# A change to a kernel

A Trainium2 kernel in raw Bass. Each change is traced through the code before it is run; then its result is given, and at the end why.

## The inputs

From the reference program:

~~~python
D_MODEL = 1024
BATCH = 1
SEQ = 512
DEPTH = 2
CONF_WIDTH = 512
CONF_KERNEL = 31
SC_WIDTH = 512
SC_KERNEL = 3
MLA_HEADS = 8
QK_NOPE = 64
QK_ROPE = 32
V_HEAD = 64
Q_LORA = 384
KV_LORA = 256
MLA_WIDTH = MLA_HEADS * V_HEAD
ROPE_THETA = 10000.0
Q_BLOCK = 128
N_BRANCH = 3
LN_EPS = 1e-5
RMS_EPS = 1e-6
DEEPNORM_ALPHA = (2 * DEPTH) ** 0.25
DEEPNORM_BETA = (8 * DEPTH) ** -0.25
ADA_SCALE = 0.5
IN_SIZES = (2 * CONF_WIDTH, CONF_WIDTH, 3 * SC_WIDTH, SC_WIDTH, Q_LORA, KV_LORA, QK_ROPE, MLA_WIDTH, N_BRANCH * D_MODEL)
D_IN = 2 * CONF_WIDTH + CONF_WIDTH + 3 * SC_WIDTH + SC_WIDTH + Q_LORA + KV_LORA + QK_ROPE + MLA_WIDTH + N_BRANCH * D_MODEL
CTX_LEN = 256
GRID_W = 64
N_MIXERS = 2
EXPAND = 2
D_INNER = EXPAND * D_MODEL
MLSTM_HEADS = 4
MLSTM_HEAD_DIM = D_INNER // MLSTM_HEADS
CHUNK = 64
CONV_K = 3
FOURIER_GROUPS = 8
FOURIER_GROUP_DIM = D_INNER // FOURIER_GROUPS
N_MLSTM_LAYERS = (DEPTH + 1) // 2
N_FOURIER_LAYERS = DEPTH // 2
EPS = 1e-6
H = MLSTM_HEADS
def setup_inputs(seed=0):
    out = dict(first_inputs(seed))
    for name, value in second_inputs(seed + 1).items():
        if name != "x":
            out[name + "_2"] = value
    return out
def setup_inputs(seed=0):
    import zlib
    import numpy as np
    out = dict(_drawn_inputs(seed))
    spreads = {}
    factors = {'b_ada': 8.0,
     'conv_a_w': 2.808,
     'conv_a_b': 8.0,
     'ln_a_g': 8.0,
     'ln_a_b': 8.0,
     'q_norm_g': 8.0,
     'kv_norm_g': 8.0,
     'w_uq': 8.0,
     'w_ukv': 4.372,
     'w_c_out': 4.558,
     'm_conv_b_2': 3.446,
     'm_b_i_2': 8.0}
    for name, (base, spread) in spreads.items():
        noise = np.random.default_rng([zlib.crc32(name.encode()), seed]).standard_normal(out[name].shape)
        drawn = base * np.exp(spread * noise) if base else spread * noise
        out[name] = __import__('jax').numpy.asarray(drawn.astype(out[name].dtype))
    for name, factor in factors.items():
        out[name] = (out[name] * factor).astype(out[name].dtype)
    return out
~~~

## The kernel

This version passes the check below. Parts that the changes do not touch are left out, as marked.

~~~python
from contextlib import ExitStack
import numpy as np
import concourse.bass as bass
from concourse import mybir
F32 = mybir.dt.float32
F32R = mybir.dt.float32r
I32 = mybir.dt.int32
ACT = mybir.ActivationFunctionType
ALU = mybir.AluOpType
AX = mybir.AxisListType.X
D = 1024
KT = D // 128
S = 512
# ... lines 14 to 23 left out
CTX = 256
SEQ = CTX + S
# ... lines 26 to 28 left out
MH = 4
DH = E2 // MH
NC = DH // 128
# ... lines 32 to 36 left out
RING = 3
# ... lines 38 to 65 left out
NVEC = _at
class Count:
    def __init__(self, known):
        self.n, self.at, self.known = 0, {}, known
# ... lines 70 to 75 left out
    def also(self, *label):
        assert label not in self.at, label
        self.at[label] = self.n
    def when(self, *label):
        return self.known[label] if self.known is not None else 1
def program(nc, io, known):
    ctx = ExitStack()
    with ctx:
        base = (nc.sbuf_base + 63) // 64 * 64
        names = [0]
        def at(offset, shape, dtype=F32):
            names[0] += 1
            return nc.alloc_sbuf_tensor_at(f"t{names[0]}_{offset}", list(shape), dtype, offset=base + offset)
        def sem(name):
            return ctx.enter_context(nc.semaphore(name))
        KB = 1024
        R_H, R_U, R_W = 0, 16 * KB, 48 * KB
        R_ADA, R_L, R_B = 84 * KB, 92 * KB, 122 * KB
        R_T, R_Q, R_V, R_C = 138 * KB, 148 * KB, 180 * KB, 196 * KB
        T = 2 * KB
# ... lines 96 to 100 left out
        ada_raw = [at(R_ADA + T * i, [128, S]) for i in range(2)]
        ada_row = at(136 * KB, [128, S])
        ada_first = [at(o * KB, [128, 2, S]) for o in (*range(92, 133, 4), *range(148, 164, 4), 144, *range(164, 196, 4))]
        q_lat, kv_lat = at(R_L, [128, 3, S]), at(R_L + 3 * T, [128, 2, S])
        qnH, qnL = at(R_L + 5 * T, [128, 3, S], F32R), at(R_L + 8 * T, [128, 3, S], F32R)
        knH, knL = at(R_L + 11 * T, [128, 2, S], F32R), at(R_L + 13 * T, [128, 2, S], F32R)
        PA = TAPS_A - 1
        a_pad, a_acc = at(R_L, [128, NA, PA + S]), at(R_L + 5 * T, [128, NA, S])
        aH, aL = at(R_L + 9 * T, [128, NA, S], F32R), at(R_L, [128, NA, S], F32R)
        sig = [at(R_H + (4 + i) * T, [128, S]) for i in range(4)] + [at(R_L + (13 + i) * T, [128, S]) for i in range(2)]
        bH, bL = at(R_B, [128, NA, S], F32R), at(R_B + 8 * KB, [128, NA, S], F32R)
        x_old = at(R_B, [128, KT, S])
        tmp = [at(R_T + T * i, [128, S]) for i in range(5)]
        b_pad = at(R_L + 9 * T, [128, TAPS_B - 1 + S])
        o_rows = at(R_L + 13 * T, [128, HEADS * VH])
# ... lines 116 to 122 left out
        ident, mask, ones = (at(R_C + T + 512 * i, [128, 128]) for i in range(3))
        vec = at(R_C + 2 * T, [128, NVEC])
        o_small = R_C + 2 * T + 4 * NVEC
        o_small += -o_small % 64
        c_in = at(o_small, [128, KT, 4])
        c_act = at(o_small + 128, [128, KT, 4])
        c_t = at(o_small + 256, [128, KT, 4])
        ada = at(o_small + 384, [128, 5, 3 * KT])
        o_small += 384 + 480 + 32
        eps_ln, eps_rms = at(o_small, [128, 1]), at(o_small + 32, [128, 1])
        scale1 = at(o_small + 64, [128, 2, KT])
# ... lines 134 to 140 stand in the diff
        x_park = nc.dram_tensor("x_park", [KT, 128, S], F32, kind="Internal").ap()
        pe_done, act_done, dve_done = sem("pe_done"), sem("act_done"), sem("dve_done")
        weights_hi, weights_lo = sem("weights_hi"), sem("weights_lo")
        raw_landed = [sem(f"raw_landed{i}") for i in range(RING)]
        ada_landed = [sem(f"ada_landed{i}") for i in range(2)]
# ... lines 146 to 150 left out
        xcH, xcL = at(100 * KB, [128, NC, SEQ], F32R), at(112 * KB, [128, NC, SEQ], F32R)
        ctx_x = at(100 * KB, [128, KT, CTX])
        ctx_tmp = [at((108 + i) * KB, [128, CTX]) for i in range(5)]
        kH, kL = at(124 * KB, [128, NC, SEQ], F32R), at(136 * KB, [128, NC, SEQ], F32R)
        qH, qL = at(148 * KB, [128, NC, S], F32R), at(156 * KB, [128, NC, S], F32R)
        qcH, qcL = at(164 * KB, [128, CTX], F32R), at(165 * KB, [128, CTX], F32R)
        xm_f = [at((166 + 3 * i) * KB, [128, SEQ]) for i in range(2)]
        xmH, xmL = at(172 * KB, [128, SEQ], F32R), at(175 * KB, [128, SEQ], F32R)
        grid_pad = at(178 * KB, [128, GR + 2, GW + 2])
        line_pad = at(178 * KB + 2688, [128, CTX + 2])
# ... lines 161 to 171 stand in the diff
        s_t = at(120 * KB, [128, 4, SEQ])
        y_b = at(132 * KB, [128, NC, S])
        g_row = at(140 * KB, [128, 2, SEQ])
# ... lines 175 to 181 stand in the diff
        mask_b = at(R_C, [128, 128])
        m_cols = at(R_C + 512, [128, 4, 4, 8])
        h_st, h_mv = at(R_C + 1024, [128, 6]), at(R_C + 1056, [128, 4, 2])
        h_sd, den = at(R_C + 1088, [128, 4]), at(R_C + 1120, [128, 4])
        fyH, fyL = at(84 * KB, [128, 16, S], F32R), at(116 * KB, [128, 16, S], F32R)
# ... lines 187 to 196 left out
        assert F0 + 24 * KB + 1056 <= R_C + T
        xm_park = nc.dram_tensor("xm_park", [MH, NC, 128, SEQ], F32, kind="Internal").ap()
        xc_park = nc.dram_tensor("xc_park", [MH, NC, 128, S], F32, kind="Internal").ap()
        s_park = nc.dram_tensor("s_park", [MH, 4, 128, SEQ], F32, kind="Internal").ap()
        ctx_landed, dft_landed, mask_landed = sem("ctx_landed"), sem("dft_landed"), sem("mask_landed")
        xm_parked, xc_parked = ([sem(f"{n}_parked{i}") for i in range(2)] for n in ("xm", "xc"))
        s_parked, xc_low = sem("s_parked"), sem("xc_low")
        xm_back, xc_back, s_back = sem("xm_back"), sem("xc_back"), sem("s_back")
        A_ORDER = [("x", 0, 0), ("gates", 0), ("x", 0, 1), ("x", 0, 2), ("x", 0, 3)]
        for h in range(MH):
            A_ORDER += [("x", h + 1, 0)] if h + 1 < MH else []
            A_ORDER += [("q", h, 0), ("q", h, 1), ("k", h, 0), ("k", h, 1)]
            A_ORDER += [("gates", h + 1)] + [("x", h + 1, c) for c in (1, 2, 3)] if h + 1 < MH else []
# ... lines 210 to 221 left out
        cp, ca, cd = (Count(known and known[i]) for i in range(3))
        p, a, d = cp.mark, ca.mark, cd.mark
        P, A, Dn = cp.when, ca.when, cd.when
# ... lines 225 to 245 left out
        def _(sp):
            sp.dma_start(c_in[:], io["c_cols"]).then_inc(c_landed, 16)
            sp.dma_start(vec[:], io["vectors"]).then_inc(consts_landed, 16)
            sp.dma_start(ident[:], io["ident"]).then_inc(consts_landed, 16)
            sp.dma_start(mask[:], io["causal"]).then_inc(consts_landed, 16)
            for k in range(1, 16, 2):
                sp.dma_start(ada_first[k][:], io["w_ada"][2 * k:2 * k + 2].rearrange("t p c -> p t c"))\
                    .then_inc(ada_first_landed[k // 4], 16)
            for r in range(RING):
                sp.dma_start(w_raw[r][:], io["blocks"][r]).then_inc(raw_landed[r], 16)
            for k in range(2):
                sp.dma_start(ada_raw[k][:], io["w_ada"][48 + k]).then_inc(ada_landed[k], 16)
            def load_block(b, slot):
                sp.wait_ge(weights_lo, b + 1)
                sp.dma_start(w_raw[slot][:], io["blocks"][b + RING]).then_inc(raw_landed[slot], 16)
            def load_two_groups(i, l, ahead=2):
                for j in range(24):
                    load_block(i * 24 + (PER_LAYER * l + j), j % RING)
                    for n in range(16):
                        k = ada_block(l, j // 12, n)
                        if ADA_STEPS[n] == j % 12 and (l == 0 or n % 2) and (ahead or k < 96 + 14):
                            sp.wait_ge(ada_sums, i * 32 + (96 * l + 16 * (j // 12) + n + 1))
                            sp.dma_start(ada_raw[k % 2][:], io["w_ada"][i * (32 if l == 0 else 16) + (48 + k + 2)])\
# ... lines 269 to 300 left out
        def _(act):
            split = [0]
            def split_to(n):
                while split[0] < min(n, NBLOCKS):
# ... lines 305 to 308 left out
                    act.activation(w_hi[b % RING][:], w_raw[b % RING][:], ACT.Copy).then_inc(weights_hi, 1)
                    split[0] += 1
            def first_ada(k):
                act.dma_start(ada_first[k][:], io["w_ada"][2 * k:2 * k + 2].rearrange("t p c -> p t c")).then_inc(ada_first_landed[k // 4], 16)
            for k in range(0, 16, 2):
                first_ada(k)
                if k == 0:
                    act.dma_start(tmp[0][:].bitcast(I32), io["positions"].partition_broadcast(128)).then_inc(pos_landed, 16)
                    act.wait_ge(c_landed, 16)
                    act.activation(c_t[:], c_in[:], ACT.Tanh, scale=0.5).then_inc(act_done, a("c_tanh"))
            def row_out(part):
# ... lines 320 to 322 left out
                act.activation(ada_row[0:1, :], banks[6][0:1, :], ACT.Copy).then_inc(act_done, a("ada_row", part))
            for j in range(KT):
                act.dma_start(x[:, j, :], io["x"][j]).then_inc(x_landed, 16)
# ... lines 326 to 332 left out
            def layer_out(l, j):
                act.wait_ge(dve_done, Dn(l, "x_norm", j))
                act.activation(x[:, j, :], x[:, j, :], ACT.Identity, bias=V("ln_b", l, j), scale=V("ln_g", l, j))\
                    .then_inc(act_done, a(l, "y", j))
            def u_high(l, j):
# ... lines 338 to 340 left out
                act.activation(uH[:, j, :], tmp[U_TMP[j % 3]][:], ACT.Copy).then_inc(act_done, a(l, "uH", j))
            def norm_squares(tiles, js, cols, label, tmp=tmp, ready=None):
                for j in js:
# ... lines 344 to 347 left out
                    act.activation(tmp[j % 2][:, 0:cols], tiles[:, j, :], ACT.Square).then_inc(act_done, a(*label, "sq", j))
            def norm_std(cols, n, label, tmp=tmp, bank=3):
                act.wait_ge(pe_done, P(*label, "sq", n - 1))
                act.activation(tmp[2][:, 0:cols], banks[bank][:, 0:cols], ACT.Sqrt, bias=eps_rms[:], scale=1.0 / (128 * n))\
                    .then_inc(act_done, a(*label, "std"))
            def norm_high(hi, j, cols, shift, label, tmp=tmp):
                act.wait_ge(dve_done, Dn(*label, "scaled", j))
                act.activation(hi[:, j, :], tmp[3 + j % 2][:, 0:cols], ACT.Identity, bias=shift).then_inc(act_done, a(*label, "uH", j))
            for l in range(L1):
# ... lines 357 to 368 left out
                def evac(dst, bank, label, step, func=ACT.Copy, **kw):
                    act.wait_ge(pe_done, P(*label))
                    act.activation(dst, bank, func, **kw).then_inc(act_done, a(*label))
# ... lines 372 to 384 left out
                act.activation(tmp[2][:], banks[2][:], ACT.Sqrt, bias=eps_rms[:], scale=1.0 / QL).then_inc(act_done, a(l, "q_std"))
# ... lines 386 to 388 left out
                for j in range(3):
                    act.wait_ge(dve_done, Dn(l, "qn", j))
                    act.activation(qnH[:, j, :], q_lat[:, j, :], ACT.Copy).then_inc(act_done, a(l, "qnH", j))
# ... lines 392 to 394 left out
                act.activation(tmp[0][:], banks[2][:], ACT.Sqrt, bias=eps_rms[:], scale=1.0 / KVL).then_inc(act_done, a(l, "kv_std"))
                for h in range(HEADS):
                    evac(qf[0:NOPE, h, :], banks[Q_BANK[h % 4]][0:NOPE, :], (l, "q", h), None)
                    if h == 2:
                        for j in range(2):
                            act.wait_ge(dve_done, Dn(l, "kn", j))
                            act.activation(knH[:, j, :], kv_lat[:, j, :], ACT.Copy).then_inc(act_done, a(l, "knH", j))
# ... lines 402 to 409 left out
                def exp_unit():
# ... lines 411 to 419 left out
                    act.activation(prob[:, u % 2, 0:n], banks[3 + u % 2][:, 0:n], ACT.Exp, bias=nb[:, u % 2:u % 2 + 1],
                                   scale=SM_SCALE, accum_out=rs[:, u % 4:u % 4 + 1]).then_inc(act_done, a(l, "exp", u))
                def probs_unit():
# ... lines 423 to 428 left out
                    act.activation(prob_t[:, u % 2, 0:n], banks[5][:, 0:n], ACT.Copy).then_inc(act_done, a(l, "probs_t", u))
                    unit[0] += 1
                def o_turn(i):
# ... lines 432 to 434 left out
                    act.activation(o_t[:, :, i * 128:(i + 1) * 128], banks[5][:].rearrange("p (c q) -> p c q", c=NA),
                                   ACT.Copy).then_inc(act_done, a(l, "o_t", i))
# ... lines 437 to 462 left out
                for j in range(NA):
                    for k, name in enumerate(("xb", "gc", "gb", "bg")):
                        def mid(j=j, k=k, name=name):
                            act.wait_ge(pe_done, P(l, name, j))
                            if name == "xb":
                                if j:
                                    act.wait_ge(dve_done, Dn(l, "bc", j - 1))
                                act.activation(tmp[2][:], banks[k % 2][:], ACT.Copy).then_inc(act_done, a(l, "xb", j))
# ... lines 471 to 479 left out
                    act.activation(bH[:, j, :], tmp[1][:], ACT.Copy).then_inc(act_done, a(l, "bH", j))
# ... lines 481 to 490 left out
                for j in range(NA):
# ... lines 492 to 503 left out
                    act.activation(cH[:, j, :], tmp[1][:], ACT.Copy, scale=0.5).then_inc(act_done, a(l, "cH", j))
# ... lines 505 to 523 left out
                act.activation(tmp[2][:], banks[3][:], ACT.Sqrt, bias=eps_ln[:], scale=1.0 / WA).then_inc(act_done, a(l, "a_std"))
                merge_gate(0, 1)
                for j in range(NA):
# ... lines 527 to 529 left out
                    act.activation(a_acc[:, j, :], a_acc[:, j, :], ACT.Identity, bias=V("ln_a_b", l, j), scale=V("ln_a_g", l, j))\
# ... lines 531 to 534 left out
                for j in range(NA):
                    act.wait_ge(dve_done, Dn(l, "a_out", j))
                    act.activation(aH[:, j, :], a_acc[:, j, :], ACT.Copy, scale=0.25).then_inc(act_done, a(l, "aH", j))
                    if j:
                        merge_gate(1, j - 1)
                for q in range(4):
# ... lines 541 to 544 left out
                    for c in range(2):
# ... lines 546 to 550 left out
                        act.activation(mH[:, j, :], sig[3 * c][:], ACT.Copy, scale=0.5).then_inc(act_done, a(l, "mH", j))
                for j in range(KT):
# ... lines 553 to 557 left out
                    act.activation(tmp[j % 2][:], banks[j % 2][:], ACT.Copy, scale=ada[:, l, 2 * KT + j:2 * KT + j + 1])\
                        .then_inc(act_done, a(l, "wo", j))
                    split_to(B_O(l) + j + 1 + RING)
                    if j == 0:
# ... lines 562 to 564 left out
                        for i in range(KT):
                            src = io["x"][i] if l == 0 else x_park[i]
# ... lines 567 to 569 left out
                    if j == 0:
                        act.wait_ge(dve_done, Dn(l, "gy", KT - 1, 2))
                        for i in range(KT):
                            act.dma_start(ctx_x[:, i, :], io["ctx"][i]).then_inc(ctx_landed, 16)
# ... lines 574 to 588 left out
                act.activation(tmp[2][:], banks[3][:], ACT.Sqrt, bias=eps_ln[:], scale=1.0 / D).then_inc(act_done, a(l, "x_std"))
# ... lines 590 to 594 left out
            norm_std(S, KT, ("n0",), bank=5)
# ... lines 596 to 598 left out
            def xm_evac(h, c):
# ... lines 600 to 602 left out
                if h and c == 1:
                    act.wait_ge(s_parked, 64 * h)
                if n >= 2:
                    act.wait_ge(xm_parked[c % 2], 16 * (n // 2))
                    act.wait_ge(dve_done, Dn("xmL", *divmod(n - 2, NC)))
                act.activation(b[:, CTX:], banks[c % 2][:], ACT.Copy).then_inc(act_done, a("xm_l", h, c))
                act.activation(b[:, 0:CTX], banks[2 + c % 2][:, 0:CTX], ACT.Copy).then_inc(act_done, a("xm", h, c))
                act.wait_ge(act_done, A("xm", h, c))
                act.dma_start(xm_park[h, c], b[:]).then_inc(xm_parked[c % 2], 16)
# ... lines 612 to 615 left out
                act.activation(xmH[:], b[:], ACT.Copy).then_inc(act_done, a("xmH", h, c))
                xms[0] += 1
            def pads(h, c):
                n, b = NC * h + c, xm_f[c % 2]
                act.wait_ge(dve_done, Dn("conv", *divmod(n - 1, NC)) if n else Dn("frames"))
                act.activation(grid_pad[:, 1:GR + 1, 1:GW + 1], b[:, CTX:].rearrange("p (r w) -> p r w", w=GW), ACT.Copy)\
                    .then_inc(act_done, a())
                act.activation(line_pad[:, 1:CTX + 1], b[:, 0:CTX], ACT.Copy).then_inc(act_done, a("pads", h, c))
# ... lines 624 to 626 left out
            def xc_high(h, c):
                act.wait_ge(dve_done, Dn("xc", h, c))
                act.dma_start(xc_park[h, c], c_acc[c % 2][:, CTX:]).then_inc(xc_parked[c % 2], 16)
                if h:
                    act.wait_ge(pe_done, P("k", h - 1, NC - 1))
                act.activation(xcH[:, c, :], c_acc[c % 2][:], ACT.Copy).then_inc(act_done, a("xcH", h, c))
            def next_tile(h, c, before):
                xm_evac(h, c)
                if before:
                    xc_tanh(*before)
# ... lines 637 to 642 stand in the diff
            for c in (1, 2, 3):
                next_tile(0, c, (0, c - 1))
            for h in range(MH):
                if h + 1 < MH:
                    next_tile(h + 1, 0, (h, NC - 1))
                else:
                    xc_tanh(h, NC - 1)
                    xc_high(h, NC - 1)
                for e in range(NC):
                    act.wait_ge(pe_done, P("q", h, e))
                    latents, context = QUERY_BANK[e]
                    act.activation(qH[:, e, :], banks[latents][:], ACT.Copy).then_inc(act_done, a("qH", h, e))
                    if h or e:
                        act.wait_ge(pe_done, P("gate_q", *divmod(NC * h + e - 1, NC)))
                        act.wait_ge(dve_done, Dn("qcL", *divmod(NC * h + e - 1, NC)))
                    act.activation(qcH[:], banks[context][:, 0:CTX], ACT.Copy).then_inc(act_done, a("qcH", h, e))
                    if e % 2:
# ... lines 660 to 671 stand in the diff
                        act.wait_ge(s_parked, 16 * (4 * h + i))
                    else:
                        act.wait_ge(xm_parked[1], 32 * (h + 1))
                        act.wait_ge(dve_done, Dn("xmL", h, NC - 1))
                    latents, context = S_BANK[i % 2]
                    act.activation(xm_f[1][:, CTX:], banks[latents][:], ACT.Copy).then_inc(act_done, a("s_l", h, i))
# ... lines 678 to 713 stand in the diff
                        act.wait_ge(dve_done, Dn("yL", h - 1, c))
                    act.dma_start(y_b[:, c, :], xc_park[h, c]).then_inc(xc_back, 16)
                for k in range(2):
                    act.wait_ge(pe_done, P("g_row", h, k))
                    act.activation(g_row[:, k, CTX:], banks[4 + k][:], ACT.Copy).then_inc(act_done, a())
                    act.activation(g_row[:, k, 0:CTX], banks[2 + k][:, 0:CTX], ACT.Copy).then_inc(act_done, a("g_row", h, k))
                def weights_dir(i):
# ... lines 721 to 723 left out
                    for k in range(2):
                        bias = m_cols[:, i, k, 4 * k + h:4 * k + h + 1]
                        act.activation(w_dir[:, k, d0:d1], w_dir[:, k, d0:d1], ACT.Exp, bias=bias).then_inc(act_done, a())
                        spans = [(0, d0)] if k == 0 else [(0, CTX), (d1, SEQ)]
                        for lo, hi in spans:
                            if lo < hi:
                                act.activation(w_dir[:, k, lo:hi], g_row[:, k, lo:hi], ACT.Exp, bias=bias).then_inc(act_done, a())
                    ca.also("w_dir", h, i)
                def values(tiles):
                    for t in tiles:
                        act.wait_ge(pe_done, P("v_t", h, t))
                        if h and t == 0:
                            act.wait_ge(pe_done, P("pv", h - 1, 3))
                        act.activation(vH[:, t, :], banks[V_BANK[t]][:], ACT.Copy).then_inc(act_done, a("vH", h, t))
# ... lines 738 to 746 left out
                def turned(i):
# ... lines 748 to 750 left out
                    act.activation(ptH[:, 0:CTX], banks[2][:, 0:CTX], ACT.Copy).then_inc(act_done, a())
                    act.activation(ptH[:, CTX:], banks[3][:], ACT.Copy).then_inc(act_done, a("ptH", h, i))
                def y_high(c):
# ... lines 754 to 756 left out
                    act.activation(yH[:, c, :], t2[2 + c % 2][:], ACT.Copy, scale=0.25).then_inc(act_done, a("yH", h, c))
                weights_dir(0)
                values(range(4))
                o_tanh(0)
                values((4, 5))
# ... lines 762 to 774 left out
                act.activation(h_sd[:], h_mv[:, :, 1], ACT.Sqrt, bias=eps_rms[:]).then_inc(act_done, a("h_std", h))
                if h + 1 < MH:
                    load_s(h + 1)
# ... lines 778 to 783 left out
                if h + 1 < MH:
                    load_xm(h + 1)
                else:
                    act.wait_ge(pe_done, P("h_t", h, NC - 1))
                    act.dma_start(d_raw[:], io["dft"]).then_inc(dft_landed, 16)
                for j in range(KT):
                    if h == MH - 1 and j == 4:
                        act.wait_ge(dft_landed, 16)
                        act.activation(dft1H[:].rearrange("p k c -> p (k c)"), d_raw[:, 0:512], ACT.Copy).then_inc(act_done, a())
                        act.activation(dft2H[:].rearrange("p k c -> p (k c)"), d_raw[:, 512:], ACT.Copy).then_inc(act_done, a("dftH"))
# ... lines 794 to 800 left out
            def fu_evac(g):
                for c in range(2):
# ... lines 803 to 805 left out
                    act.activation(f_uH[:, c, :], banks[c][:], ACT.Copy).then_inc(act_done, a("f_uH", g, c))
                    split_to(B_FU(g) + c + 1 + RING)
            def fy_evac(g):
                for t in range(4):
# ... lines 810 to 812 left out
                    act.activation(f_yH[:, t, :], banks[F_BANK[t % 3]][:, 0:256], ACT.Copy).then_inc(act_done, a("f_yH", g, t))
            def fz_evac(g):
# ... lines 815 to 817 left out
                act.activation(f_b[:], banks[5][:, 0:HP], ACT.Copy, scale=V("not_first")).then_inc(act_done, a("f_b", g))
# ... lines 819 to 824 left out
            def fy_high(g):
                for c in range(2):
                    act.wait_ge(dve_done, Dn("fy", g, c))
                    act.activation(fyH[:, 2 * g + c, :], f_s[c][:], ACT.Copy, scale=0.5).then_inc(act_done, a("fyH", g, c))
# ... lines 829 to 842 left out
            for j in range(KT):
                act.wait_ge(dve_done, Dn("out", j))
                act.dma_start(io["out"][j], x[:, j, :]).then_inc(out_stored, 16)
            act.wait_ge(out_stored, 16 * KT)
        @block.vector
        def _(dve):
# ... lines 849 to 854 left out
            def low(dst, src, hi, *label):
                dve.tensor_tensor(dst, src, hi.bitcast(F32), ALU.subtract).then_inc(dve_done, d(*label))
            def twice_sigmoid_times(dst, tanh, by, *label):
                dve.scalar_tensor_tensor(dst, tanh, 1.0, by, ALU.add, ALU.mult).then_inc(dve_done, d(*label))
            def low_of(scale, dst, src, hi, *label):
                dve.scalar_tensor_tensor(dst, src, scale, hi.bitcast(F32), ALU.mult, ALU.subtract).then_inc(dve_done, d(*label))
            dve.memset(ones[:], 1.0).then_inc(dve_done, d())
# ... lines 862 to 867 left out
            def first_ada_part(part):
                acc = ada_acc[part // 2][0] if part < 4 else tmp[4]
# ... lines 870 to 879 left out
                cd.also("ada_first", part)
            def ada_out(row, bias, first, n, at=0):
                dve.tensor_tensor(ada[:, row, first:first + n], banks[7][:, at + first:at + first + n],
                                  V("b_ada", bias, first, n), ALU.add).then_inc(dve_done, d())
            made = [0]
            def products(block):
                l, at = divmod(block, PER_LAYER)
                while made[0] < 16 * ADA_PARTS * (l + 1):
# ... lines 888 to 893 left out
                    acc, src, c = ada_acc[g % 2][which], ada_raw[k % 2], c_act[:, tile, col:col + 1]
# ... lines 895 to 940 left out
            cd.also("first_out")
# ... lines 942 to 946 left out
            def norm_recip(cols, label, tmp=tmp):
                wa(*label, "std")
                dve.reciprocal(tmp[2][:, 0:cols], tmp[2][:, 0:cols]).then_inc(dve_done, d())
# ... lines 950 to 965 left out
            for l in range(L1):
# ... lines 967 to 1006 left out
                def rotate(dst, bank, *label):
                    wd()
                    dve.tensor_tensor(tmp[3][64:96, :], bank[64:96, :], rope[64:96, :], ALU.mult).then_inc(dve_done, d())
                    dve.tensor_tensor(tmp[4][64:96, :], bank[96:128, :], rope[96:128, :], ALU.mult).then_inc(dve_done, d())
# ... lines 1011 to 1232 left out
            def conv(h, c, first=0, last=12):
                w = lambda k: V("m_conv_w", 0, 9 * (NC * h + c) + k)
                bias = V("m_conv_b", 0, NC * h + c)
# ... lines 1236 to 1239 left out
                if n >= 2 and first == 0:
                    dve.wait_ge(xc_low, n - 1)
                    dve.wait_ge(xc_parked[c % 2], 16 * (n // 2))
# ... lines 1243 to 1247 left out
                for out, src, k in order[first:last]:
                    if out is line and k == 3 or out is grid and k == 0:
                        dve.tensor_scalar(out, src, w(k), bias, ALU.mult, ALU.add).then_inc(dve_done, d())
# ... lines 1251 to 1312 left out
            dve.memset(g_one[0:8, :], 1.0).then_inc(dve_done, d())
            dve.scalar_tensor_tensor(g_e[0:8, :], g_z[0:8, :], -1.0, g_z[0:8, :], ALU.mult, ALU.min).then_inc(dve_done, d("g_abs"))
            wa("g_ln")
            dve.scalar_tensor_tensor(g_lf[0:8, :], g_z[0:8, :], 0.0, g_e[0:8, :], ALU.min, ALU.subtract).then_inc(dve_done, d())
# ... lines 1317 to 1321 left out
            for k in range(2):
                for op, src, dst in ((ALU.add, g_lf, g_F[k]), (ALU.max, None, g_M[k])):
                    if op is ALU.max:
                        wd()
                        G = g_G if k == 0 else g_Mb
                        dve.tensor_tensor(G[0:8, :], g_in[0:8, :], g_F[k][0:8, :], ALU.subtract).then_inc(dve_done, d())
# ... lines 1328 to 1334 left out
                dve.tensor_tensor(g_m[k][0:8, :], g_F[k][0:8, :], g_M[k][0:8, :], ALU.add).then_inc(dve_done, d())
            wd()
            dve.tensor_copy(g_G[32:40, :], g_Mb[0:8, :]).then_inc(dve_done, d("g_G"))
            wp("cols")
            cols = banks[4][:, 0:128].rearrange("p (i k r) -> p i k r", i=4, k=4)
            dve.tensor_scalar(m_cols[:, :, 0:2, :], cols[:, :, 0:2, :], -1.0, None, ALU.mult).then_inc(dve_done, d())
            dve.tensor_copy(m_cols[:, :, 2:4, :], cols[:, :, 2:4, :]).then_inc(dve_done, d("m_cols"))
            dve.wait_ge(mask_landed, 16)
# ... lines 1343 to 1350 left out
            def weigh(h, i):
                d0, d1 = CTX + 128 * i, CTX + 128 * (i + 1)
                if i == 0:
                    dve.wait_ge(s_back, 64 * (h + 1))
# ... lines 1355 to 1379 left out
            for h in range(MH):
                def values(tiles):
                    for t in tiles:
                        wa("vH", h, t)
                        low(vL[:, t, :], banks[V_BANK[t]][:], vH[:, t, :], "vL", h, t)
# ... lines 1385 to 1513 left out
        def _(pe):
# ... lines 1515 to 1518 left out
            def w_at(b, s):
                h, lo = w_hi[b % RING], w_lo[b % RING]
# ... lines 1521 to 1565 left out
            def sum_rows(bank, tile, n, j, label):
                pe.matmul(bank[:], ones[:], tile, start=(j == 0), stop=(j == n - 1)).then_inc(pe_done, p(*label))
# ... lines 1568 to 1596 left out
            for l in range(L1):
# ... lines 1598 to 1756 left out
                cp.also(l, "a_mean")
# ... lines 1758 to 1799 left out
            def pair(b, slots, lat, con, bank, label, free, end):
# ... lines 1801 to 1803 left out
                for n, s in enumerate(slots):
                    wh, wl = w_at(b, s)
                    first, last = n == 0, n == len(slots) - 1
                    product(banks[bank][:], wh, wl, *lat(n), first, last)
                    mm = product(banks[2 + bank][:, 0:CTX], wh, wl, *con(n), first, last)
                mm.then_inc(pe_done, p(*label))
                if end:
                    cp.also("block", b)
# ... lines 1812 to 1838 left out
            def gate_x(h, c):
# ... lines 1840 to 1843 left out
                if c == 0:
                    cp.also("block", AB["gates", h])
            def gate_q(h, e):
                gate(GQ + e, (qH[:, e, :], qL[:, e, :]), (qcH[:], qcL[:]), ("gate_q", h, e), [(dve_done, Dn("qcL", h, e))])
            def gate_k(h, e):
                gate(GK + e, (kH[:, e, CTX:], kL[:, e, CTX:]), (kH[:, e, 0:CTX], kL[:, e, 0:CTX]), ("gate_k", h, e),
# ... lines 1850 to 1856 left out
            norm_sums(range(KT), S, ("n0",), bank=5)
            for k in range(KT):
                pe.wait_ge(dve_done, Dn("n0", "uL", k))
                for c in range(2):
                    mm = product(banks[c][:], *w_at(AB["x", 0, c], k), uH[:, k, :], uL[:, k, :], k == 0, k == KT - 1)
                    if k == KT - 1:
                        mm.then_inc(pe_done, p("xm", 0, c))
                        cp.also("block", AB["x", 0, c])
# ... lines 1865 to 1869 left out
            for h in range(MH):
# ... lines 1871 to 1875 left out
                for k in range(NC):
                    pe.wait_ge(xc_low, NC * h + k + 1)
                    for e in range(3):
# ... lines 1879 to 1886 left out
                        if k == NC - 1:
                            mm.then_inc(pe_done, p("q", h, e))
                            if e == 1:
                                cp.also("block", b)
# ... lines 1891 to 1894 left out
                for e in range(NC):
# ... lines 1896 to 1898 left out
                    else:
                        gate_k(h, e - 1)
                gate_k(h, NC - 1)
# ... lines 1902 to 1911 left out
                        product(banks[latents][:], qh, ql, kH[:, k, CTX:], kL[:, k, CTX:], k == 0, k == NC - 1)
                        mm = product(banks[context][:, 0:CTX], qh, ql, kH[:, k, 0:CTX], kL[:, k, 0:CTX], k == 0, k == NC - 1)
                    mm.then_inc(pe_done, p("scores", h, i))
                if h + 1 < MH:
                    gate_x(h + 1, 0)
                    for c in (1, 2, 3):
# ... lines 1918 to 1924 stand in the diff
                else:
                    pe.wait_ge(act_done, A("s", MH - 1, 3))
                u_chunk(banks[0], B_Z(h) + 2 * i, ("o", h, i))
            def z_chunk(h, i):
                if h or i:
# ... lines 1930 to 1936 stand in the diff
                    o = 32 * i + 8 * k
                    mm = pe.transpose(banks[4][:, o:o + 8], rows[0:8, CTX + 128 * i:CTX + 128 * (i + 1)], ident[0:8, 0:8])
            mm.then_inc(pe_done, p("cols"))
            for h in range(MH):
                def values(tiles):
                    for t in tiles:
                        if t >= 4:
                            pe.wait_ge(dve_done, Dn("vL", h, t - 4))
                        elif t >= 2:
                            pe.wait_ge(act_done, A("g_row", h, 1))
                        elif h:
                            pe.wait_ge(dve_done, Dn("x2", h - 1, 6 + t))
                        for c in range(NC):
                            mm = pe.transpose(banks[V_BANK[t]][:, 128 * c:128 * (c + 1)], xm_t[:, c, 128 * t:128 * (t + 1)], ident[:])
                        mm.then_inc(pe_done, p("v_t", h, t))
                def turn(i):
                    pe.wait_ge(dve_done, Dn("p_sum", h, i))
                    pe.wait_ge(dve_done, Dn("ptL", h, i - 1) if i else Dn("vL", h, 3))
                    for t in range(6):
                        bank, o = (banks[2], t) if t < 2 else (banks[3], t - 2)
                        mm = pe.transpose(bank[:, 128 * o:128 * (o + 1)], p_sum[:, 128 * t:128 * (t + 1)], ident[:])
# ... lines 1958 to 1971 left out
                for k in range(2):
                    r = 32 * k + 4 * k + h
                    one_hot = ident[32 * k:32 * k + 8, r:r + 1].to_broadcast([8, 128])
                    rows = g_G[32 * k:32 * k + 8, :]
                    pe.matmul(banks[4 + k][:], one_hot, rows[:, CTX:], start=True, stop=True)
                    pe.matmul(banks[2 + k][:, 0:CTX], one_hot, rows[:, 0:CTX], start=True, stop=True).then_inc(pe_done, p("g_row", h, k))
                pe.wait_ge(xm_back, 16 * NC * (h + 1))
# ... lines 1979 to 1987 stand in the diff
                turn(1)
                z_chunk(h, 1)
                weighted_values(1)
                turn(2)
                o_chunk(h, 2)
                weighted_values(2)
                turn(3)
                z_chunk(h, 2)
# ... lines 1996 to 1999 left out
                z_chunk(h, 3)
                turn_back(2)
                turn_back(3)
                for c in range(NC):
                    pe.wait_ge(dve_done, Dn("yL", h, c))
                    for j in range(4):
# ... lines 2006 to 2012 left out
                        if c == NC - 1:
                            mm.then_inc(pe_done, p("out", h, j))
                            if j % 2:
                                cp.also("block", b)
# ... lines 2017 to 2035 left out
            def st2(g):
# ... lines 2037 to 2039 left out
                for bank, part, table in ((4, 0, 0), (5, 1, 4), (6, 1, 0)):
                    for t in range(4):
                        mm = product(banks[bank][:, 0:HP], f_yH[:, t, 128 * part:128 * (part + 1)], f_yL[:, t, 128 * part:128 * (part + 1)],
# ... lines 2043 to 2067 left out
    return cp.at, ca.at, cd.at
def columns(v):
    return np.ascontiguousarray(np.asarray(v).reshape(-1, 128).T)
# ... lines 2071 to 2110 left out
def vectors_of(g):
    v = np.zeros((128, NVEC), np.float32)
    def put(name, l, cols):
        v[:cols.shape[0], VEC[name, l]:VEC[name, l] + cols.shape[1]] = cols
# ... lines 2115 to 2141 left out
def second_blocks(g):
# ... lines 2143 to 2145 left out
    def gates(h):
# ... lines 2147 to 2155 left out
    out = [x_block(0, 0), gates(0)] + [x_block(0, c) for c in (1, 2, 3)]
    for h in range(MH):
# ... lines 2158 to 2160 left out
        out += [gates(h + 1)] + [x_block(h + 1, c) for c in (1, 2, 3)] if more else []
# ... lines 2162 to 2178 left out
def second_layout(g):
# ... lines 2180 to 2189 left out
    return {
        "ctx": np.ascontiguousarray(g["ctx_2"][0].T.reshape(KT, 128, CTX)),
        "dft": np.ascontiguousarray(dft.astype(np.float32)),
        "anticausal": np.where(np.arange(128)[None, :] >= np.arange(128)[:, None], 0.0, -1e30).astype(np.float32),
    }
def layout(inputs):
# ... lines 2196 to 2202 left out
    out = {
        "x": np.ascontiguousarray(g["x"][0].T.reshape(KT, 128, S)),
# ... lines 2205 to 2214 left out
def kernel(**inputs):
# ... lines 2216 to 2218 left out
    def build(known):
        nc = bacc.Bacc("TRN2", target_bir_lowering=False, num_devices=1)
        io = {n: nc.dram_tensor(n, a.shape, mybir.dt.from_np(a.dtype), kind="ExternalInput").ap() for n, a in arrays.items()}
        io["out"] = nc.dram_tensor("out", (KT, 128, S), F32, kind="ExternalOutput").ap()
# ... lines 2223 to 2227 left out
~~~

## The check

Each version is built for the chip and then run in the instruction-level simulator with its race detector on. The run must end, and the outputs must be finite and agree with the reference within bounds. A version can fail by a data race, a semaphore race, a deadlock, NaN or inf, wrong values, a read of memory that it has not written, or a refusal by the build. The simulator fills memory that was never written with NaN and refuses most reads of bytes that still belong to an earlier tile.

## Change 1, to the kernel above

~~~diff
--- before.py
+++ after.py
@@ -134,7 +134,8 @@
         mx, nb, ri = (at(o_small + 128 + 32 * i, [128, 2]) for i in range(3))
         rs = at(o_small + 224, [128, 4])
         o_small += 256
-        ada_acc = [[at(o + T * k, [128, S]) for k in range(2)] for o in (R_ADA + 2 * T, o_small)]
+        o_acc = o_small
+        ada_acc = [[at(o + T * k, [128, S]) for k in range(2)] for o in (R_ADA + 2 * T, o_acc)]
         o_small += 2 * T
         assert base + o_small <= nc.sbuf_usable_end, o_small
         banks = [ctx.enter_context(nc.psum_tensor(f"bank{i}", [128, 512], F32)) for i in range(8)]
@@ -161,11 +162,11 @@
         c_acc = [at((182 + 3 * i) * KB, [128, SEQ]) for i in range(2)]
         gate_w = at(188 * KB, [128, 3 * NC, 128], F32R)
         c_sig = at(194 * KB, [128, SEQ])
-        g_in, g_z, g_e, g_lf, g_one = (at((84 + 3 * i) * KB, [128, SEQ]) for i in range(5))
-        g_F = [at((99 + 3 * i) * KB, [128, SEQ]) for i in range(2)]
-        g_M = [at((105 + 3 * i) * KB, [128, SEQ]) for i in range(2)]
-        g_m = [at((111 + 3 * i) * KB, [128, SEQ]) for i in range(2)]
-        g_Mb = at(117 * KB, [128, SEQ])
+        g_in, g_z, g_e, g_lf, g_one = (at(o * KB, [128, SEQ]) for o in (172, 175, 178, 188, 191))
+        g_F = [at((100 + 3 * i) * KB, [128, SEQ]) for i in range(2)]
+        g_M = [at((106 + 3 * i) * KB, [128, SEQ]) for i in range(2)]
+        g_m = [at((112 + 3 * i) * KB, [128, SEQ]) for i in range(2)]
+        g_Mb = at(96 * KB, [128, SEQ])
         xm_t = at(84 * KB, [128, NC, SEQ])
         y_a = at(84 * KB, [128, NC, S])
         vH, vL = at(96 * KB, [128, 6, DH], F32R), at(108 * KB, [128, 6, DH], F32R)
@@ -175,7 +176,7 @@
         w_dir = at(146 * KB, [128, 2, SEQ])
         p_sum = at(152 * KB, [128, SEQ])
         ptH, ptL = at(155 * KB, [128, SEQ], F32R), at(158 * KB, [128, SEQ], F32R)
-        g_G = at(161 * KB, [128, SEQ])
+        g_G = at(o_acc, [128, SEQ])
         h_c = at(164 * KB, [128, 4, DH])
         yH, yL = at(172 * KB, [128, NC, S], F32R), at(180 * KB, [128, NC, S], F32R)
         t2 = [at((188 + 2 * i) * KB, [128, S]) for i in range(4)]
@@ -637,6 +638,12 @@
                 pads(h, c)
                 if before:
                     xc_high(*before)
+            def load_xm(h):
+                for c in range(NC):
+                    act.dma_start(xm_t[:, c, :], xm_park[h, c]).then_inc(xm_back, 16)
+            def load_s(h):
+                for i in range(4):
+                    act.dma_start(s_t[:, i, :], s_park[h, i]).then_inc(s_back, 16)
             next_tile(0, 0, None)
             act.wait_ge(dve_done, Dn("gate_w", 0))
             split_to(AB["gates", 0] + 1 + RING - 1)
@@ -660,12 +667,23 @@
                         split_to(AB["q", h, e // 2] + 1 + RING)
                 if h + 1 < MH:
                     xc_tanh(h + 1, 0)
+                else:
+                    for i in range(2):
+                        act.wait_ge(xm_parked[i], 8 * NC * MH)
+                        act.wait_ge(xc_parked[i], 8 * NC * MH)
+                    load_xm(0)
+                    act.dma_start(mask_b[:], io["anticausal"]).then_inc(mask_landed, 16)
                 for e in range(NC):
                     act.wait_ge(pe_done, P("k", h, e))
                     act.activation(kH[:, e, CTX:], banks[e % 2][:], ACT.Copy, scale=DH ** -0.5).then_inc(act_done, a("kH", h, e))
                     act.activation(kH[:, e, 0:CTX], banks[2 + e % 2][:, 0:CTX], ACT.Copy, scale=DH ** -0.5).then_inc(act_done, a("kcH", h, e))
                     if e % 2:
                         split_to(AB["k", h, e // 2] + 1 + RING)
+                if h == MH - 1:
+                    act.wait_ge(pe_done, P("gate_k", h, NC - 1))
+                    for bank, lo, hi in ((banks[6], 0, CTX), (banks[7], CTX, SEQ)):
+                        act.activation(g_in[0:8, lo:hi], bank[64:72, 0:hi - lo], ACT.Copy).then_inc(act_done, a())
+                        act.activation(g_z[32:40, lo:hi], bank[96:104, 0:hi - lo], ACT.Copy).then_inc(act_done, a("g_low", lo))
                 for i in range(4):
                     act.wait_ge(pe_done, P("scores", h, i))
                     if i:
@@ -678,36 +696,21 @@
                     act.activation(xm_f[1][:, 0:CTX], banks[context][:, 0:CTX], ACT.Copy).then_inc(act_done, a("s", h, i))
                     act.wait_ge(act_done, A("s", h, i))
                     act.dma_start(s_park[h, i], xm_f[1][:]).then_inc(s_parked, 16)
+                    if h == MH - 1 and i == 0:
+                        act.wait_ge(dve_done, Dn("g_abs"))
+                        act.activation(g_e[0:8, :], g_e[0:8, :], ACT.Exp).then_inc(act_done, a("g_exp"))
+                        act.wait_ge(act_done, A("g_exp"))
+                        act.activation(g_e[0:8, :], g_e[0:8, :], ACT.Ln, bias=ones[0:8, 0:1]).then_inc(act_done, a("g_ln"))
                 if h + 1 < MH:
                     xc_high(h + 1, 0)
                     act.wait_ge(pe_done, P("block", AB["gates", h + 1]))
                     split_to(AB["gates", h + 1] + 1 + RING)
                     for c in (1, 2, 3):
                         next_tile(h + 1, c, (h + 1, c - 1) if c > 1 else None)
-            act.wait_ge(pe_done, P("gates"))
-            for bank, lo, hi in ((banks[6], 0, CTX), (banks[7], CTX, SEQ)):
-                act.activation(g_in[0:8, lo:hi], bank[64:72, 0:hi - lo], ACT.Copy).then_inc(act_done, a())
-                act.activation(g_z[32:40, lo:hi], bank[96:104, 0:hi - lo], ACT.Copy).then_inc(act_done, a("g_low", lo))
-            act.wait_ge(dve_done, Dn("g_abs"))
-            act.activation(g_e[0:8, :], g_e[0:8, :], ACT.Exp).then_inc(act_done, a("g_exp"))
-            act.wait_ge(act_done, A("g_exp"))
-            act.activation(g_e[0:8, :], g_e[0:8, :], ACT.Ln, bias=ones[0:8, 0:1]).then_inc(act_done, a("g_ln"))
+            act.wait_ge(s_parked, 64 * MH)
+            load_s(0)
             act.wait_ge(dve_done, Dn("m_cols"))
             act.activation(m_cols[:, :, 2:4, :], m_cols[:, :, 2:4, :], ACT.Exp, scale=-1.0).then_inc(act_done, a("guard"))
-            def load_xm(h):
-                for c in range(NC):
-                    act.dma_start(xm_t[:, c, :], xm_park[h, c]).then_inc(xm_back, 16)
-            def load_s(h):
-                for i in range(4):
-                    act.dma_start(s_t[:, i, :], s_park[h, i]).then_inc(s_back, 16)
-            for i in range(2):
-                act.wait_ge(xm_parked[i], 8 * NC * MH)
-                act.wait_ge(xc_parked[i], 8 * NC * MH)
-            act.wait_ge(s_parked, 64 * MH)
-            act.wait_ge(pe_done, P("cols"))
-            load_xm(0)
-            load_s(0)
-            act.dma_start(mask_b[:], io["anticausal"]).then_inc(mask_landed, 16)
             for h in range(MH):
                 for c in range(NC):
                     if h:
@@ -1918,7 +1921,6 @@
                         xm(h + 1, c)
                         if c > 1:
                             gate_x(h + 1, c - 1)
-            cp.also("gates")
             def o_chunk(h, i):
                 if h or i:
                     pe.wait_ge(*((act_done, A("o", h, i - 1)) if i else (dve_done, Dn("x2", h - 1, 4))))
@@ -1930,7 +1932,6 @@
                     pe.wait_ge(dve_done, Dn("z_gate", h, i - 1) if i else Dn("x2", h - 1, 5))
                 u_chunk(banks[1], B_Z(h) + 2 * i + 1, ("z", h, i))
             o_chunk(0, 0)
-            z_chunk(0, 0)
             pe.wait_ge(dve_done, Dn("g_G"))
             for i in range(4):
                 for k, rows in enumerate(g_M + g_m):
@@ -1979,9 +1980,10 @@
                 values(range(4))
                 if h:
                     o_chunk(h, 0)
-                values((4, 5))
-                if h:
-                    z_chunk(h, 0)
+                    values((4, 5))
+                z_chunk(h, 0)
+                if h == 0:
+                    values((4, 5))
                 turn(0)
                 o_chunk(h, 1)
                 weighted_values(0)
~~~

### Trace

1. The hunks, in order.
 - (a) `o_acc` names the old `o_small` value; `ada_acc` keeps its addresses.
 - (b) `g_in, g_z, g_e, g_lf, g_one` go to 172, 175, 178, 188, 191 KB; `g_F` to 100, 103; `g_M` to 106, 109; `g_m` to 112, 115; `g_Mb` to 96.
 - (c) `g_G` goes from 161 KB to `o_acc`.
 - (d) `load_xm` and `load_s` are defined earlier.
 - (e) At h = 3, after the q evacuations, ACT waits for the parks, loads `xm_t`, and loads `mask_b`. After the k evacuations it reads banks 6 and 7.
 - (f) `Exp`/`Ln` on `g_e` follow s(3,0). The old tail with P("gates") and P("cols") waits goes; `s_parked` and `load_s(0)` stay.
 - (g) PE loses label "gates"; `z_chunk(0, 0)` moves behind `values(range(4))`.

2. Size of `g_G`. [128, 768] F32 is 3072 bytes; the reserved area is `2 * T` = 4096 bytes. It fits, and total space does not grow. Does ADA work still use `ada_acc[1]`? `acc` is picked by `ada_acc[g % 2][which]`, so the products alternate between this pair and the pair at 88-92 KB. The passing code put `g_z` (87-90 KB) and `g_e` (90-93 KB) over that other pair, so its use had ended. With alternating groups the same holds for this one, except for a possible last group whose lines are left out; most of the `made` loop lines are not printed. The printed loop runs `while made[0] < 16 * ADA_PARTS * (l + 1)` per layer, driven by blocks consumed before this point. No printed line uses `ada_acc` later.

3. What did the new g tiles cover, and is it dead?
 - `g_in` 172-175 and `g_z` 175-178 lie on `xmH`, `xmL`. Their readers on PE are the `gate_x` matmuls. ACT writes them after `act.wait_ge(pe_done, P("gate_k", h, NC - 1))` with h = 3. `gate_x(3, 2)` is issued in head 2's tail. `gate_x(3, 3)` has no printed call; the head's opening lines are left out. MATMULs complete in program order by the Trainium skill's TensorE page, so anything issued before gate_k(3,3) is finished.
 - `g_e` 178-181 lies on `grid_pad` and part of `line_pad` (178 KB + 2688 to +3720). Conv (3,3) reads them on DVE. ACT waited `Dn("xc", 3, 3)` before `xcH`, and DVE writes `g_e` behind g_low (step 4), which ACT issues after that wait.
 - `g_lf`, `g_one` 188-194 lie exactly on `gate_w` (12 x 128 x 4 = 6 KB). Its last reader is gate_k(3,3).

4. Can `dve.memset(g_one[0:8, :], 1.0)` run before gate_k(3,3) ends? The wait ahead of it is left out. The next instruction reads `g_z[0:8]`, while ACT fills only `g_z[32:40]`. A printed write of `g_z[0:8]` does not exist, so it sits above the memset in DVE order and itself needs "g_low". Since no instruction stands between the memset and that read, the memset follows the g_low wait, and g_low follows P("gate_k",3,3). Closed by the ACT wait.

5. `g_F`, `g_M`, `g_m` span 100-118 KB, over `xcH` 100-112 and the head of `xcL` 112-124. Last readers are the k(3,*) matmuls, all before gate_k(3,3) in PE order. Scores read `qH`, `qL`, `kH`, `kL` at 124-164 KB; nothing new touches those while scores still run. In particular `g_G` at 161 would have hit `qL` (156-164), but it has moved to `o_acc`. `g_Mb` is 96-99, clear of `xm_t` 84-96 and `g_F` at 100.

6. Early `load_xm(0)` into 84-96 KB. What reads there? Possibly context activations, whose declaration is left out. Those feed `xm(h, c)` products, last xm(3,3) in head 2's tail. ACT has passed `P("q", 3, 3)`, later in PE order, so those matmuls are done. DRAM side: `8 * NC * MH` = 128 on each of `xm_parked[0..1]` and `xc_parked[0..1]`. Each receives two DMAs per head x 4 heads x 16 = 128, all issued before, xc(3,3) being in `xc_high(h, NC - 1)`. Full counts are waited for, which the Trainium skill's DMA page requires. The later `xm_parked[1]` wait at 32*4 = 128 agrees.

7. `mask_b` at 196-196.5 KB overlaps `c_sig` at 194-197 KB, and is now loaded earlier. The last tanh is `xc_tanh(3, 3)`; the product that consumes it is DVE "xc" (3,3); `xc_high` on ACT waits `Dn("xc", h, c)` before the DMA is issued. No later `c_sig` write occurs, because `xc_tanh(h + 1, 0)` is in the other arm. Closed.

8. `load_s(0)` into 120-132 KB covers the tail of `xcL` and most of `kH`. It waits `s_parked` 64*4 = 256: all 16 parks landed, so s(3,3) was evacuated and scores(3,3) finished. `g_m` ends at 118 KB, so the removed P("cols") wait protected nothing there now. `y_b` at 132-140 follows the same park wait. `guard` keeps its `m_cols` wait.

9. Banks. ACT reads banks 6, 7 while PE may run scores(3,0). Do `S_BANK` entries name 6 or 7? The tuple is left out, but the gate sums stay in 6 and 7 across heads: scores of heads 0-2 run between gate products whose sum is read only once, at the end. Scores there would destroy them. So `S_BANK` avoids 6 and 7, and no collision arises. `values(0)`, `values(1)` follow the g_G wait, itself after g_low. Operands stay legal: ACT reads PSUM and writes F32 SBUF at starts 0 and 32 as before.

10. Deadlock through the new `act.wait_ge(dve_done, Dn("g_abs"))` after s(3,0)? DVE needs g_low, already issued by ACT, and its head-3 work (`qcL`, `kL`), whose ACT inputs precede. Weight lows need highs; ACT did `split_to(AB["k", 3, 1] + 1 + RING)` earlier. DVE then waits "g_ln", which ACT issues without needing PE. PE scores (3,1..3) wait at most on DVE's `kL`, which comes before g_abs, and on the ACT evacuations s(3,0), before the new wait, and s(3,1), right after the Ln. PE `o_chunk(0, 0)` waits A("s",3,3), then g_G, then cols, then m_cols lets ACT pass. No cycle. The Exp to Ln dependence has `wait_ge(act_done, A("g_exp"))`.

11. `z_chunk(0, 0)` later. Weight blocks stay in order: o(0,0), z(0,0), o(0,1). The three ring blocks after the last k block are exactly those, split already. For h = 0 the stream is values 0-3, z, values 4-5. z has no wait at h = 0, i = 0 beyond weights and o's entry wait. Bank 1 was free already before A("s",3,3): its last tenant k(3,3) was read before gate_k(3,3). ACT runs `values(range(4))`, `o_tanh(0)`, `values((4, 5))`; o(0,0) is complete earlier, and v_t(0,4) sits behind z, which does not depend on ACT's next step. For h ≥ 1 the order is unchanged. The lines after ACT's `values((4, 5))` are left out, but an earlier z can only release them sooner than the h ≥ 1 order does.

12. Other overlaps. `vH` 96-108 and `vL` 108-120 cover `g_Mb`, `g_F`, `g_M`, `g_m`. The cols transposes read `g_M`, `g_m` before v_t(0,*) in PE order, and `g_F`, `g_Mb` are finished at g_G, for which PE waits. `t2` at 188-196 and `yH` at 172 are written after g_row, also behind g_G.

13. Label "gates": a remaining use in the left-out lines would fail the build lookup; the printed use is removed together with it.

14. Weighing: every new overlap closes. The riskiest access is the DVE/ACT reuse of `gate_w` and `xmH`/`xmL`, closed by `P("gate_k", h, NC - 1)`; next is `mask_b` over `c_sig`, closed by `Dn("xc", h, c)`. The residual risk lies in unseen lines. The forecast is a pass.

Verdict before the run: it passes the check (chance of passing: 86 in 100).

### Result

The version passed the check. It also gave the right result on a Trainium2 chip.

## Why change 1 passed

A near version failed with a data race:

~~~text
RaceCondition: Single-core race (core 0)
WRITE(t139_122880_187) without proper synchronization with prior op READ(t134_120832_182) which is DVE instruction #1622, but this WRITE is only synchronized with DVE instructions through #1610. The current op is SDMA packets on HWDGE queue of Activation (qActDynamicHW) engines 0,1,2,3,4,5,6,7,8,9,10,11,12,13,14,15 (#110 on engine 0).
[cut]
~~~

From that version to this one:

~~~diff
--- before.py
+++ after.py
@@ -167,5 +167,5 @@
         g_M = [at((106 + 3 * i) * KB, [128, SEQ]) for i in range(2)]
         g_m = [at((112 + 3 * i) * KB, [128, SEQ]) for i in range(2)]
-        g_Mb = at(118 * KB, [128, SEQ])
+        g_Mb = at(96 * KB, [128, SEQ])
         xm_t = at(84 * KB, [128, NC, SEQ])
         y_a = at(84 * KB, [128, NC, S])
~~~

The tightest place is `load_s(0)`. It fills `s_t` at 120 to 132 KB after `act.wait_ge(s_parked, 64 * MH)` alone, because the change removed `act.wait_ge(pe_done, P("cols"))` and moved the load ahead of `act.wait_ge(dve_done, Dn("m_cols"))`, each of which had ordered it behind the whole gate scan. Nothing now makes this load wait for the DVE scan. Placement must keep the scan tiles out of `s_t`: `g_m` ends at 118 KB, and `g_Mb = at(96 * KB, [128, SEQ])` takes 96 to 99 KB.

The near version had `g_Mb` at 118 KB. A tile of 768 * 4 = 3072 bytes ends at 121 KB, so 1 KB lay inside `s_t`. In the message 122880 = 120 * 1024 is `s_t`, and 120832 = 118 * 1024 is `g_Mb`. The ACT-queue write was ordered only through DVE #1610, while the read is #1622. That read is likely a max scan over `g_Mb`; the message does not print the instruction.

At 96 KB the neighbours are clear: `xm_t` is 12 KB and ends at 96, and `g_F` starts at 100. The later owner `vH` is written only after `P("v_t", h, t)`, behind PE's `pe.wait_ge(dve_done, Dn("g_G"))`. The overlap rule comes from the code and the message.

The trace in hindsight. The forecast was right. Step 8 decided it, with the placement in step 5: `g_m` ends at 118 KB and `g_Mb` lies at 96 to 99 KB, so the dropped P("cols") wait guards no byte of `s_t`. Step 12 closes the later overlap with `vH` by the g_G wait. Step 2 (last `ada_acc` use), step 6 (what read 84 to 96 KB), step 9 (`S_BANK` avoiding banks 6 and 7) and parts of steps 3, 4, 10 and 13 rested on left-out lines or inference. The earlier tenant of 96 to 99 KB was not named either. The pass settles these doubts for the simulator, and the reported chip result was right as well.

To carry over. When a reload moves ahead of a computation and its wait on that computation is removed, compute the byte end of every scratch tile still in use and compare it with the start of the reload's destination.
